# Chunk-pair packing of the block-inverse coupling step in the mixer, with retuned scheduler costs, priorities and engine choices

A Trainium2 kernel in Tile, reviewed for correctness before it was run.

## The reference

~~~python
import jax, jax.numpy as jnp
from jax import lax
import numpy as np
D_MODEL = 1024
BATCH = 1
SEQ = 512
DEPTH = 2
DEC_BATCH = 8
DEC_SEQ = 1
PAST_LEN = 4096
PAGE_SIZE = 128
N_META = 16
HEAD_DIM = 64
D_R = D_MODEL
N_HEADS = D_R // HEAD_DIM
D_C = D_MODEL
CONV_W = 3
LORA_W = 64
LORA_A = 64
LORA_G = 128
D_SHIFT = 3 * D_R + LORA_W + LORA_A + LORA_G
D_PROJ = D_SHIFT + 3 * D_C + 2 * D_MODEL
D_FF = 2816
RMS_EPS = 1e-6
GN_EPS = 64e-5
kernel_name = 'rwkv7_shortconv_macaron_hybrid_step'
def _rmsnorm(x, g):
    xf = x.astype(jnp.float32)
    y = xf * lax.rsqrt(jnp.mean(jnp.square(xf), axis=-1, keepdims=True) + RMS_EPS)
    return (y * g.astype(jnp.float32)).astype(x.dtype)
def _swiglu(x, w_in, w_out):
    gate, up = jnp.split(x @ w_in, 2, axis=-1)
    return (jax.nn.silu(gate) * up) @ w_out
def _wkv_step(S, inp):
    r_t, w_t, k_t, v_t, a_t, b_t = inp
    Sa = jnp.einsum('bhvk,bhk->bhv', S, a_t)
    S = S * w_t[:, :, None, :] + Sa[..., None] * b_t[:, :, None, :] + v_t[..., None] * k_t[:, :, None, :]
    y = jnp.einsum('bhvk,bhk->bhv', S, r_t)
    return S, y
def _mixer(xn, wkv0, shift0, conv0, w_in, mu_shift, w0, w_w2, a0, w_a2, w_g2,
           k_k, k_a, r_k, lnx_w, lnx_b, conv_w, w_o):
    f32 = jnp.float32
    bsz, L, _ = xn.shape
    proj = xn @ w_in
    ps, pc, pg = jnp.split(proj, [D_SHIFT, D_SHIFT + 3 * D_C], axis=-1)
    prev = jnp.concatenate([shift0[:, None, :].astype(ps.dtype), ps[:, :-1]], axis=1)
    xs = (ps + (prev - ps) * mu_shift).astype(f32)
    new_shift = ps[:, -1].astype(shift0.dtype)
    r, k, v, lw, la, lg = jnp.split(
        xs, [D_R, 2 * D_R, 3 * D_R, 3 * D_R + LORA_W, 3 * D_R + LORA_W + LORA_A], axis=-1)
    w_log = -jax.nn.softplus(-(w0.astype(f32) + jnp.tanh(lw) @ w_w2.astype(f32))) - 0.5
    decay = jnp.exp(-jnp.exp(w_log))
    a = jax.nn.sigmoid(a0.astype(f32) + la @ w_a2.astype(f32))
    g = jax.nn.sigmoid(lg) @ w_g2.astype(f32)
    def hs(t):
        return t.reshape(bsz, L, N_HEADS, HEAD_DIM)
    kk = hs(k * k_k.astype(f32))
    kk = kk / jnp.maximum(jnp.sqrt(jnp.sum(jnp.square(kk), axis=-1, keepdims=True)), 1e-12)
    kh = hs(k * (1.0 + (a - 1.0) * k_a.astype(f32)))
    ah, rh, vh, wh = hs(a), hs(r), hs(v), hs(decay)
    seq_in = tuple(jnp.moveaxis(t, 1, 0) for t in (rh, wh, kh, vh, -kk, kk * ah))
    S_T, y = lax.scan(_wkv_step, wkv0.astype(f32), seq_in)
    y = jnp.moveaxis(y, 0, 1)
    mu = jnp.mean(y, axis=-1, keepdims=True)
    var = jnp.mean(jnp.square(y - mu), axis=-1, keepdims=True)
    yn = ((y - mu) * lax.rsqrt(var + GN_EPS)).reshape(bsz, L, D_R) * lnx_w.astype(f32) + lnx_b.astype(f32)
    bonus = (jnp.sum(rh * kh * r_k.astype(f32), axis=-1, keepdims=True) * vh).reshape(bsz, L, D_R)
    y_a = ((yn + bonus) * g).astype(xn.dtype)
    gb, gc, hc = jnp.split(pc, 3, axis=-1)
    u = gc * hc
    u_pad = jnp.concatenate([conv0.astype(u.dtype), u], axis=1)
    z = conv_w[0] * u_pad[:, 0:L] + conv_w[1] * u_pad[:, 1:L + 1] + conv_w[2] * u_pad[:, 2:L + 2]
    new_conv = u_pad[:, -(CONV_W - 1):].astype(conv0.dtype)
    y_b = gb * z
    gate_a, gate_b = jnp.split(pg, 2, axis=-1)
    m = jax.nn.sigmoid(gate_a) * y_a + jax.nn.sigmoid(gate_b) * y_b
    return m @ w_o, S_T.astype(wkv0.dtype), new_shift, new_conv
def _trunk(x, wkv_in, shift_in, conv_in, p):
    new_wkv, new_shift, new_conv = [], [], []
    for l in range(DEPTH):
        x = x + 0.5 * _swiglu(_rmsnorm(x, p['norm_ffn1'][l]), p['ffn1_w_in'][l], p['ffn1_w_out'][l])
        h, s_w, s_s, s_c = _mixer(
            _rmsnorm(x, p['norm_mix'][l]), wkv_in[l], shift_in[l], conv_in[l],
            p['w_in'][l], p['mu_shift'][l], p['w0'][l], p['w_w2'][l], p['a0'][l], p['w_a2'][l],
            p['w_g2'][l], p['k_k'][l], p['k_a'][l], p['r_k'][l], p['lnx_w'][l], p['lnx_b'][l],
            p['conv_w'][l], p['w_o'][l])
        x = x + h
        x = x + 0.5 * _swiglu(_rmsnorm(x, p['norm_ffn2'][l]), p['ffn2_w_in'][l], p['ffn2_w_out'][l])
        new_wkv.append(s_w)
        new_shift.append(s_s)
        new_conv.append(s_c)
    y = _rmsnorm(x, p['norm_final'])
    return y, jnp.stack(new_wkv), jnp.stack(new_shift), jnp.stack(new_conv)
def setup_inputs(seed: int = 0) -> dict:
    key = jax.random.key(seed)
    ks = jax.random.split(key, 28)
    def nrm(k, shape, s):
        return jax.random.normal(k, shape, jnp.float32) * s
    return {
        'x_prompt': nrm(ks[0], (BATCH, SEQ, D_MODEL), 1.0),
        'x_sample': nrm(ks[1], (DEC_BATCH, DEC_SEQ, D_MODEL), 1.0),
        'state_wkv': nrm(ks[2], (DEPTH, DEC_BATCH, N_HEADS, HEAD_DIM, HEAD_DIM), 0.3),
        'state_shift': nrm(ks[3], (DEPTH, DEC_BATCH, D_SHIFT), 1.0),
        'state_conv': nrm(ks[4], (DEPTH, DEC_BATCH, CONV_W - 1, D_C), 1.0),
        'meta_tokens': nrm(ks[5], (N_META, D_MODEL), 1.0),
        'norm_ffn1': 1.0 + nrm(ks[6], (DEPTH, D_MODEL), 0.02),
        'ffn1_w_in': nrm(ks[7], (DEPTH, D_MODEL, 2 * D_FF), D_MODEL ** -0.5),
        'ffn1_w_out': nrm(ks[8], (DEPTH, D_FF, D_MODEL), D_FF ** -0.5),
        'norm_mix': 1.0 + nrm(ks[9], (DEPTH, D_MODEL), 0.02),
        'w_in': nrm(ks[10], (DEPTH, D_MODEL, D_PROJ), D_MODEL ** -0.5),
        'mu_shift': jax.random.uniform(ks[11], (DEPTH, D_SHIFT), jnp.float32),
        'w0': jax.random.uniform(ks[12], (DEPTH, D_R), jnp.float32, minval=-4.0, maxval=1.0),
        'w_w2': nrm(ks[13], (DEPTH, LORA_W, D_R), 0.1 * LORA_W ** -0.5),
        'a0': nrm(ks[14], (DEPTH, D_R), 0.1),
        'w_a2': nrm(ks[15], (DEPTH, LORA_A, D_R), 0.5 * LORA_A ** -0.5),
        'w_g2': nrm(ks[16], (DEPTH, LORA_G, D_R), LORA_G ** -0.5),
        'k_k': 0.85 + nrm(ks[17], (DEPTH, D_R), 0.02),
        'k_a': 1.0 + nrm(ks[18], (DEPTH, D_R), 0.02),
        'r_k': nrm(ks[19], (DEPTH, N_HEADS, HEAD_DIM), 0.1),
        'lnx_w': 1.0 + nrm(ks[20], (DEPTH, D_R), 0.02),
        'lnx_b': nrm(ks[21], (DEPTH, D_R), 0.02),
        'conv_w': nrm(ks[22], (DEPTH, CONV_W, D_C), CONV_W ** -0.5),
        'w_o': nrm(ks[23], (DEPTH, D_MODEL, D_MODEL), D_MODEL ** -0.5),
        'norm_ffn2': 1.0 + nrm(ks[24], (DEPTH, D_MODEL), 0.02),
        'ffn2_w_in': nrm(ks[25], (DEPTH, D_MODEL, 2 * D_FF), D_MODEL ** -0.5),
        'ffn2_w_out': nrm(ks[26], (DEPTH, D_FF, D_MODEL), D_FF ** -0.5),
        'norm_final': 1.0 + nrm(ks[27], (D_MODEL,), 0.02),
    }
def reference(x_prompt, x_sample, state_wkv, state_shift, state_conv, meta_tokens,
              norm_ffn1, ffn1_w_in, ffn1_w_out, norm_mix, w_in, mu_shift, w0, w_w2, a0,
              w_a2, w_g2, k_k, k_a, r_k, lnx_w, lnx_b, conv_w, w_o, norm_ffn2,
              ffn2_w_in, ffn2_w_out, norm_final):
    p = dict(norm_ffn1=norm_ffn1, ffn1_w_in=ffn1_w_in, ffn1_w_out=ffn1_w_out,
             norm_mix=norm_mix, w_in=w_in, mu_shift=mu_shift, w0=w0, w_w2=w_w2, a0=a0,
             w_a2=w_a2, w_g2=w_g2, k_k=k_k, k_a=k_a, r_k=r_k, lnx_w=lnx_w, lnx_b=lnx_b,
             conv_w=conv_w, w_o=w_o, norm_ffn2=norm_ffn2, ffn2_w_in=ffn2_w_in,
             ffn2_w_out=ffn2_w_out, norm_final=norm_final)
    bp = x_prompt.shape[0]
    dt = x_prompt.dtype
    meta = jnp.broadcast_to(meta_tokens.astype(dt)[None], (bp, N_META, D_MODEL))
    xp = jnp.concatenate([meta, x_prompt], axis=1)
    wkv0 = jnp.zeros((DEPTH, bp, N_HEADS, HEAD_DIM, HEAD_DIM), dt)
    shift0 = jnp.zeros((DEPTH, bp, D_SHIFT), dt)
    conv0 = jnp.zeros((DEPTH, bp, CONV_W - 1, D_C), dt)
    yp, p_wkv, p_shift, p_conv = _trunk(xp, wkv0, shift0, conv0, p)
    y_prompt = yp[:, N_META:]
    y_sample, s_wkv, s_shift, s_conv = _trunk(x_sample, state_wkv, state_shift, state_conv, p)
    return (y_prompt, y_sample, p_wkv, p_shift, p_conv, s_wkv, s_shift, s_conv)
_drawn_inputs = setup_inputs
def setup_inputs(seed=0):
    import zlib
    import numpy as np
    out = dict(_drawn_inputs(seed))
    spreads = {}
    factors = {'norm_ffn1': 3.418,
     'w_w2': 6.672,
     'k_k': 84.484,
     'lnx_w': 27.487,
     'lnx_b': 27.08,
     'norm_ffn2': 5.359,
     'norm_final': 30.072,
     'r_k': 4.176}
    for name, (base, spread) in spreads.items():
        noise = np.random.default_rng([zlib.crc32(name.encode()), seed]).standard_normal(out[name].shape)
        drawn = base * np.exp(spread * noise) if base else spread * noise
        out[name] = __import__('jax').numpy.asarray(drawn.astype(out[name].dtype))
    for name, factor in factors.items():
        out[name] = (out[name] * factor).astype(out[name].dtype)
    return out
~~~

## The kernel before

This version passed the check below.

Parts that the change does not touch are left out, as marked.

~~~python
import heapq
from contextlib import ExitStack
import concourse.bass as bass
import concourse.tile as tile
from concourse import mybir
F32 = mybir.dt.float32
F32R = mybir.dt.float32r
AF = mybir.ActivationFunctionType
ALU = mybir.AluOpType
AX = mybir.AxisListType
PSUM = bass.MemoryType.PSUM
DRAM = bass.MemoryType.DRAM
P = 128
DEPTH = 2
NMETA = 16
SEQ = 512
L = NMETA + SEQ
NB = 8
NT = L + NB
H2 = NT // 2
H = L // 2
NB5 = -(-NT // P)
KD = 8
FFT = 22
GROUPS = [(0, 4), (4, 4), (8, 4), (12, 4), (16, 6)]
OPND = ("B11", "T1", "B21", "B22", "T2", "T3", "T4")
NHS = 10
TB = {"t": 4, "u": 3}
C = 48
NC = L // C
HC = C // 2
D = 64
QW = 2 * C + D
MW = QW + 2 * C
NMV = 3
RW = C + D
NH = 16
MIX = [dict(boost={'k': 874, 'v': 2000, 'c': 2000, 'g': -1500, 'f': -1000, 'm': -940, 's': -860, 'i': 2131, 'w': -6000, 'e': 1682, 'h': 765},
            ka=4, gated=[0, 1, 0, 0, 0, 2, 0, 2, 0, 0, 1, 1, 0, 2, 2, 2, 1, 0, 2, 1, 0, 0, 0, 0, 1, 1, 0, 0, 3, 0, 1, 1],
            same=3000, inv=(),
            vector=('ka', 'kh', 'kt', 'm', 'mb', 'rk', 'rnip', 'rt', 's3a', 'sl', 'sw', 'u', 'yl', 'zg')),
       dict(boost={'k': 1457, 'v': -1000, 'c': 2063, 'g': 100, 'f': -5869, 'm': -1268, 's': 1000, 'i': 1498, 'w': 50, 'e': -2663, 'h': -2000},
            ka=4, gated=[0, 3, 0, 0, 1, 0, 0, 1, 1, 0, 2, 2, 1, 0, 0, 1, 0, 1, 1, 2, 1, 1, 1, 1, 1, 1, 1, 0, 0, 0, 1, 0],
            same=3000, inv=(),
            vector=('bv', 'kh', 'kql', 'kt', 'm', 'mb', 'rk', 'rt', 's3a', 'sl', 'u', 'zg'))]
LATE = 4.0
SHARE = 0.7
FIRST = -300
NORM = 1000
SETUP = -60
XB = 100
WB = 2
SQ_V = (7,)
Y_G = (2, 5)
RMS_EPS = 1e-6
GN_EPS = 64e-5
CDEC = 0.6065306597126334
_PC = {}
_o = 0
for _n, _w in (("g1", 8), ("gm", 8), ("g2", 8), ("mu", 26), ("w0", 8), ("a0", 8), ("kk", 8), ("ka", 8),
               ("rk", 8), ("lnw", 8), ("lnb", 8), ("cw", 24)):
    _PC[_n] = (_o, _w)
    _o += _w
NPAR = _o
TABLES = {AF.Exp: 6, AF.Ln: 6, AF.Tanh: 2, AF.Sigmoid: 2, AF.Sqrt: 3, AF.Silu: 18}
ENGINES = ("tensor", "vector", "scalar", "gpsimd", "sync")
class Op:
    __slots__ = ("seq", "eng", "fn", "args", "kw", "cost", "lat", "npred", "succ", "ready", "prio", "tiles", "first",
                 "tab", "cols0", "cols", "pad", "port")
class Slots:
    def __init__(self, pool, bufs, gate):
# ... lines 72 to 75 left out
class Engine:
    def __init__(self, sched, name):
        self.sched, self.name = sched, name
    def __getattr__(self, fn):
        return lambda *a, **k: self.sched.add(self.name, fn, a, k)
class Sched:
    HOPS = {("tensor", "vector"): 0.2, ("tensor", "scalar"): 0.2, ("vector", "tensor"): 0.25, ("scalar", "tensor"): 0.28,
# ... lines 83 to 85 left out
    HOP = 0.2
    DMA_FIXED = 1.8
    LASTING = ("cp", "wp", "dp", "act", "ps")
    DMA_RATE = 3.6e5
    TABLE = 1.3
    TICK, BUSY = 3.4133, 3060
    def __init__(self, tc):
# ... lines 93 to 95 left out
        self.ops, self.acc, self.free, self.slots, self.life = [], {}, {}, {}, {}
        self.same, self.pad, self.port = 0, 0.0, 0.0
        self.tick, self.cols, self.fast = 0, 0.0, False
        self.table, self.end, self.gate, self.dma, self.boost, self.kept, self.coming = None, 0.0, 0.0, 0.0, 0, [], []
# ... lines 100 to 116 left out
    def price(self, eng, fn, out, ins, kw):
        n = self.width(out)
        if fn == "dma_start":
            return 0.48, 4 * n * out.shape[0] / self.DMA_RATE
        if eng == "tensor":
            if fn == "transpose" or kw.get("is_transpose"):
                return n / 1200 + 2e-3, self.HOP
            return (max(n, 256) / 2400 + 12e-3 if ins[0].dtype == F32R else n / 600 + 6e-3), self.HOP
        if eng == "vector":
            if fn == "memset":
                return 8e-3 + n / 960, self.HOP
            if fn == "reciprocal":
                return 0.12 + n * 6.16e-3, self.HOP
            if fn == "tensor_reduce":
                n = self.width(ins[0])
            return (0.15 if len(ins) > 2 else 0.09) + n / 960, self.HOP
        if eng == "scalar":
            psum = any(x.tensor.space == PSUM for x in ins + [out])
            return (0.05 if psum else 0.095) + (0.09 if "scale" in kw else 0) + n / 1200, self.HOP
        return (0.28 + n * 1.7e-3 if fn == "tensor_tensor" else 0.2 + n * 1e-3), self.HOP
    def add(self, eng, fn, args, kw):
        o = Op()
        o.seq, o.eng, o.fn, o.args, o.kw = len(self.ops), eng, fn, args, kw
        out = kw["out"] if "out" in kw else args[0]
        ins = [x for x in list(args) + list(kw.values()) if hasattr(x, "tensor") and x is not out]
        o.cost, o.lat = self.price(eng, fn, out, ins, kw)
        o.tab = TABLES.get(kw.get("func")) if eng == "scalar" else None
        o.pad = self.pad
        o.port = eng == "gpsimd" or eng == "vector" and sum(
            x.tensor.space not in (PSUM, DRAM) and self.width(x) > 1 for x in ins) > 1
        o.succ, o.ready, o.prio, o.first, o.tiles, o.npred = [], 0.0, o.seq - self.boost, [], [], 0
        if eng == "tensor":
            o.cols0 = (o.cost - 12e-3) * 2400
            o.cols = o.cols0 * ins[0].shape[0] / 128
        w = (kw["lhsT"] if "lhsT" in kw else args[1]) if eng == "tensor" else None
        preds, needs, opens = {}, {}, {}
        for ap, wr in [(x, False) for x in ins] + [(out, True)]:
            t = ap.tensor
            if not hasattr(t, "tag_meta"):
# ... lines 156 to 248 left out
    def flush(self):
# ... lines 250 to 257 left out
        for _ in range(len(self.ops)):
            t, e = min((max(self.free.get(e, 0.0), 0.0 if avail[e] else self.wait[e][0][0]), e)
                       for e in ENGINES if avail[e] or self.wait[e])
            while self.wait[e] and self.wait[e][0][0] <= t:
# ... lines 262 to 309 left out
class Build:
    def __init__(self, ctx, tc, io):
        self.ctx, self.tc, self.nc, self.io = ctx, tc, Sched(tc), io
    def consts(self):
        nc, tc = self.nc, self.tc
        cp = self.cp = self.ctx.enter_context(tc.tile_pool(name="cp", bufs=1))
        self.wp = self.ctx.enter_context(tc.tile_pool(name="wp", bufs=2))
        self.dp = self.ctx.enter_context(tc.tile_pool(name="dp", bufs=1, space=DRAM))
        self.psp = self.ctx.enter_context(tc.tile_pool(name="ps", bufs=2, space=PSUM))
# ... lines 319 to 321 left out
        pt = cp.tile([P, DEPTH * NPAR + KD], F32, name="par")
# ... lines 323 to 327 left out
        ct = cp.tile([P, w], F32, name="cst")
        nc.sync.dma_start(out=ct[:, :P], in_=cc[:, :P])
        nc.sync.dma_start(out=ct[:, P:], in_=cc[:, P:w])
        st = self.wp.tile([P, 1024], F32, tag="raw", name="cstr")
        nc.sync.dma_start(out=st[:, :3 * P], in_=cc[:, w:])
        cr = cp.tile([P, 3 * P], F32R, name="cr")
# ... lines 334 to 344 left out
        for n, v in (("eps", RMS_EPS), ("neps", -0.5 * RMS_EPS), ("gneps", GN_EPS)):
            t = cp.tile([P, 1], F32, name="b_" + n)
            nc.vector.memset(t, v)
            self.bias[n] = t
        self.R = cp.tile([P, NT], F32, name="R")
        self.fD = [self.dp.tile([KD, P, L], F32, name=n) for n in ("mbD", "gsD")]
        self.XD = self.dp.tile([KD, P, NT], F32, name="XD")
# ... lines 352 to 354 left out
    def load_split(self, src, n):
# ... lines 356 to 359 left out
        rt = wp.tile([P, 1024], F32, tag="raw", name="raw", **self.one(wp))
        raw = rt[:, :n]
        nc.sync.dma_start(out=raw, in_=src)
        hi = wp.tile([P, 1024], F32R, tag="hi", name="hi")
        nc.scalar.activation(out=hi[:, :n], in_=raw, func=AF.Copy)
        lo = wp.tile([P, 1024], F32R, tag="lo", name="lo")
# ... lines 366 to 368 left out
    def accum(self, name):
        return self.psp.tile([P, 2, 512], F32, tag="ps", name=name)
    def bank(self, name):
        return self.ps2.tile([P, 512], F32, tag="pt", name=name)
    def half(self, acc):
        return acc[:, :, :self.n // 2]
    def evict(self, acc, fn):
        h = self.n // 2
        if isinstance(acc, tuple):
# ... lines 378 to 395 left out
    def rms_sum(self, pool, X, out, gain=None, sq_g=(), add_v=SQ_V, fast=False):
        nc, n = self.nc, self.n
        acc = None
        for k in range(KD):
            sq = pool.tile([P, NT], F32, tag="t", name="sq", bufs=4)[:, :n]
# ... lines 401 to 408 left out
            else:
                if fast and k == KD - 1:
                    wide = pool.tile([P, 1024], F32, tag="S", name="wide", bufs=2)[:, :NB5 * P]
                    nc.gpsimd.memset(wide[:, n:], 1.0)
                    a2 = wide[:, :n]
                else:
                    a2 = pool.tile([P, NT], F32, tag="u", name="sqa", bufs=TB["u"])[:, :n]
# ... lines 416 to 418 left out
    def rms_fast(self, pool, wide, out):
# ... lines 420 to 426 left out
        sm = pool.tile([P, 6, NB5], F32, tag="sm", name="sm", bufs=1)
# ... lines 428 to 434 left out
        dg = pool.tile([P, 1024], F32, tag="S", name="dg", bufs=2)[:, :NB5 * P].rearrange("p (a b) -> p a b", a=NB5)
# ... lines 436 to 444 left out
    def prep(self, pool, X, l, gname, **kw):
        nc, n = self.nc, self.n
        xh, xl = [], []
        for k in range(KD):
            g = self.pcol(l, gname, k)
            xh.append(self.act.tile([P, NT], F32R, tag=f"xh{k}", name="xh")[:, :n])
            xl.append(self.act.tile([P, NT], F32R, tag=f"xl{k}", name="xl")[:, :n])
# ... lines 452 to 455 left out
    def operands(self, sp, X, l, gname):
# ... lines 457 to 460 left out
        for k in range(KD // 2):
            k2 = k + KD // 2
            ta, tb = (sp.tile([P, 1024], F32, tag="S", name=x, bufs=2)[:, :3 * (NT // 2)].rearrange("p (a b) -> p a b", a=3)[:, :, :h]
                      for x in ("ta", "tb"))
            e = sp.tile([P, NT], F32, tag="e", name="e", bufs=2)[:, :n]
# ... lines 466 to 474 left out
            for src, cs, pool, tag in ((ta[:, 0:2, :], ("B11", "T1"), self.act, f"x%s{k2}"), (v2(e), ("B21", "B22"), self.act, f"x%s{k}"),
                                       (tb, ("T2", "T3", "T4"), sp, f"xx%s{k}")):
                m = len(cs)
                hi, lo = (pool.tile([P, m * (NT // 2)], F32R, tag=tag % q, name="x" + q + tag[-1],
# ... lines 479 to 485 left out
    def weight_sums(self, sp, ra, rb):
# ... lines 487 to 489 left out
        def split(src, names, tag=None):
            n = len(names) * q
            if tag:
                hi, lo = (sp.tile([P, q], F32R, tag=tag + x, name="w" + x, bufs=1) for x in "hl")
            else:
                self.nsp += 1
                wp = self.wp2 if self.nsp % 2 else self.wp
                hi, lo = (wp.tile([P, 1024], F32R, tag=t, name=t)[:, :n] for t in ("hi", "lo"))
# ... lines 498 to 502 left out
        s12 = sp.tile([P, 2 * q], F32, tag="S", name="s12", bufs=2)
        s34 = sp.tile([P, 2 * q], F32, tag="S", name="s34", bufs=2)
# ... lines 505 to 512 left out
    def one(self, wp):
        return dict(bufs=1) if wp is self.wp2 else {}
    def pair_weights(self, sp, w1, f, u):
        return self.weight_sums(sp, self.load_raw(w1[f, u]), self.load_raw(w1[f + 1, u]))
    def load_raw(self, src):
        self.nw += 1
        wp = self.wp2 if self.nw % 2 else self.wp
        raw = wp.tile([P, 1024], F32, tag="raw", name="raw", **self.one(wp))
        self.nc.sync.dma_start(out=raw, in_=src)
        return raw
    def ffn(self, sp, X, w1, w2, l, gname, **kw):
        nc, n = self.nc, self.n
        h = n // 2
        V, A, G = nc.vector, nc.scalar, nc.gpsimd
        R = self.R[:, :n]
        hs = {}
        def hsplit(j, src):
            hh, hl = (sp.tile([P, NT], F32R, tag=t, name=t, bufs=NHS)[:, :n] for t in ("hh", "hl"))
# ... lines 531 to 533 left out
        def tmp(tag, name, w=NT):
            return sp.tile([P, w], F32, tag=tag, name=name, bufs=TB[tag])
        xh, xl = [], []
        for k in range(KD):
            g = self.pcol(l, gname, k)
            a, b = (sp.tile([P, NT], F32R, tag=t, name="y" + t, bufs=NHS)[:, :n] for t in ("hh", "hl"))
# ... lines 540 to 589 left out
        def pair(f, u, sink, w=None):
            w = self.pair_weights(sp, w1, f, u) if w is None else w
            x, y, z = (self.bank(t) for t in "xyz")
            s1, s2, s5 = (sp.tile([P, NT // 2], F32, tag="sn", name="sn", bufs=4)[:, :h] for _ in range(3))
# ... lines 594 to 668 left out
        d = sp.tile([P, 1], F32, tag="d", name="d", bufs=1)
# ... lines 670 to 672 left out
    def mixer(self, l, xh, xl, mD):
        tc, nc, io, cst, R = self.tc, self.nc, self.io, self.cst, self.R
        V, G, A, T, S = nc.vector, nc.gpsimd, nc.scalar, nc.tensor, nc.sync
# ... lines 676 to 680 left out
        E = lambda n: V if n in opt['vector'] else G
        with ExitStack() as ctx:
            pp = ctx.enter_context(tc.tile_pool(name=f"mx{l}", bufs=1))
            psp = ctx.enter_context(tc.tile_pool(name=f"mps{l}", bufs=2, space=PSUM))
            dd = ctx.enter_context(tc.tile_pool(name=f"mdr{l}", bufs=2, space=DRAM))
            def tmp(name, n=544, bufs=7):
                return pp.tile([P, n], F32, tag="tA", name=name, bufs=bufs)
            def tmr(name, n=544):
                return pp.tile([P, n], F32R, tag="tA", name=name, bufs=7)
            def tmf(name, n=544):
                return pp.tile([P, n], F32, tag="tF", name=name, bufs=4)
            def tmg(name, n=L):
                return pp.tile([P, n], F32, tag="tG", name=name, bufs=1)
            nc.boost = SETUP
            omu = pp.tile([P, 26], F32, name="omu")
            o, _ = _PC["mu"]
            V.tensor_scalar(out=omu, in0=self.par[l][:, o:o + 26], scalar1=-1.0, scalar2=1.0, op0=ALU.mult, op1=ALU.add)
            nkk = pp.tile([P, 8], F32, name="nkk")
            o, _ = _PC["kk"]
            V.tensor_scalar(out=nkk, in0=self.par[l][:, o:o + 8], scalar1=-1.0, scalar2=None, op0=ALU.mult)
            oka = pp.tile([P, 8], F32, name="oka")
            o, _ = _PC["ka"]
            V.tensor_scalar(out=oka, in0=self.par[l][:, o:o + 8], scalar1=-1.0, scalar2=1.0, op0=ALU.mult, op1=ALU.add)
            def prow(n, w=8):
                o, _ = _PC[n]
                return self.par[l][:, o:o + w]
            sst = pp.tile([P, 2, NB], F32, name="sst")
            S.dma_start(out=sst, in_=io["sshift"][l][:, 24:])
            scv = tmp("scv")[:, :KD * 2 * NB].rearrange("p (a j b) -> p a j b", a=KD, j=2)
            S.dma_start(out=scv, in_=io["sconv"][l])
            NS = pp.tile([P, 26, 1 + NB], F32, name="NS")
            cs0 = pp.tile([P, KD, NB], F32, name="cs0")
            cs1 = tmp("cs1")[:, :KD * NB].rearrange("p (a b) -> p a b", a=KD)
            cw = lambda j: prow("cw", 24)[:, j * 8:(j + 1) * 8]
            b8 = lambda ap: ap.unsqueeze(2).to_broadcast([P, KD, NB])
            G.tensor_tensor(out=cs0, in0=scv[:, :, 0, :], in1=b8(cw(0)), op=ALU.mult)
            G.tensor_tensor(out=cs1, in0=scv[:, :, 1, :], in1=b8(cw(1)), op=ALU.mult)
            G.tensor_tensor(out=cs0, in0=cs0, in1=cs1, op=ALU.add)
            CVP = pp.tile([P, KD, 2], F32, name="CVP")
            CVS = pp.tile([P, KD, 2, NB], F32, name="CVS")
            G.tensor_copy(out=CVS[:, :, 0, :], in_=scv[:, :, 1, :])
            SGA = pp.tile([P, 2, KD, NB], F32, name="SGA")
            GSs = pp.tile([P, KD, NB], F32, name="GSs")
            MBs = pp.tile([P, KD, NB], F32, name="MBs")
            mvs = []
            for i in range(NMV):
                mv = pp.tile([P, 6, MW], F32, name=f"mv{i}")
                G.tensor_copy(out=mv[:, :, 2 * C:QW], in_=cst["id2"].unsqueeze(1).to_broadcast([P, 6, D]))
                mvs.append(mv)
            BK = pp.tile([P, NC, 2 * C], F32, name="BK")
# ... lines 731 to 734 left out
            for i in range(2):
                t = pp.tile([P, NC, 2 * C], F32, name=f"Yd{i}")
                G.memset(t, 0.0)
                yds.append(t)
            off = pp.tile([P, NC, C], F32, name="off")
            G.memset(off, 0.0)
            def mname(c):
                return "mask" if c % 2 == 0 else "mask2"
            def mvc(mv, c):
                o = (c % 2) * 2 * C
# ... lines 745 to 753 left out
            def shift(i, acc, out, sample=None, dup=False):
# ... lines 755 to 759 left out
                n = NT if sample is not None else L
                A.activation(out=t[:, :n], in_=ps[:, 1:1 + n], func=AF.Copy, scale=omu[:, i:i + 1])
                pv, tv = ps[:, 0:L], t[:, :L]
                if dup:
                    pv, tv = g3(pv), g3(tv)
                V.scalar_tensor_tensor(out=out[:, :, 0, :] if dup else out, in0=pv, scalar=pc("mu", i), in1=tv, op0=ALU.mult, op1=ALU.add)
                if dup:
                    A.activation(out=out[:, :, 1, :], in_=out[:, :, 0, :], func=AF.Copy)
                if sample is not None:
                    V.scalar_tensor_tensor(out=sample, in0=sst[:, i - 24, :], scalar=pc("mu", i), in1=t[:, L:NT],
                                           op0=ALU.mult, op1=ALU.add)
            def split_act(src, name):
                h = pp.tile([P, 1, NT], F32R, name=name + "h")
                lo = pp.tile([P, 1, NT], F32R, name=name + "l")
                A.activation(out=h[:, 0, :], in_=src, func=AF.Copy)
                V.tensor_tensor(out=lo[:, 0, :], in0=src, in1=h[:, 0, :].bitcast(F32), op=ALU.subtract)
                return [h[:, 0, :]], [lo[:, 0, :]]
# ... lines 777 to 781 left out
            tw = pp.tile([P, NT], F32R, name="tw")
            ta = pp.tile([P, NT], F32R, name="ta")
            for t, h, lo in ((tw, slice(0, D), slice(D, P)), (ta, slice(D, P), slice(0, D))):
                A.activation(out=t[h, :], in_=xw[h, :NT], func=AF.Copy)
                V.tensor_tensor(out=t[lo, :], in0=xw[h, :NT], in1=t[h, :].bitcast(F32), op=ALU.subtract)
            def lora(hi, lo, c0, t):
                acc = self.accum("acc")
                for i, w in enumerate((hi, lo)):
# ... lines 790 to 798 left out
            SPL = [(0, 6), (6, 11)]
            PCS = [(0, 2, 4), (1, 3, 5), (6, 8, 10), (7, 9)]
            def stage_k(p):
# ... lines 802 to 826 left out
                pe = s["pe"] = pp.tile([P, NC], F32, tag="pe", name="pe", bufs=NMV)
                G.tensor_copy(out=pe.unsqueeze(2), in_=pm[:, :, C:C + 1])
                def chunks(t, o, par):
                    n = 6 - par
                    return t[:, 0:n, o:o + C]
                def halves(ap, par):
                    return ap[:, par::2, :]
                kq = tmp("kq")
# ... lines 835 to 839 left out
                for s0 in range(0, L, H):
                    w = psp.tile([P, 512], F32, tag="wk", name="wn")
# ... lines 842 to 850 left out
                A.activation(out=ip[:, :L], in_=cum[:, :L], func=AF.Exp, scale=CDEC)
                ka = tmp("ka")
                E('ka').tensor_tensor(out=ka[:, :L], in0=k[:, :L], in1=a[:, :L], op=ALU.mult)
                for h in range(2):
                    hs = slice(h * D, (h + 1) * D)
                    V.scalar_tensor_tensor(out=BKv[hs, :, h, :], in0=g3(ka[hs, :L]), scalar=pc("kk", p)[hs],
                                           in1=g3(rn[hs, :L]), op0=ALU.mult, op1=ALU.mult)
                if p > 0:
                    r = tmp("r")
                    shift(p, proj(p), r[:, :L])
                fill(p, 2)
                for par in range(2):
                    E('rt').tensor_tensor(out=chunks(mv, par * (QW - C) + C, par), in0=halves(c3(r[:, :L]), par),
                                    in1=halves(pm[:, :, 1:], par), op=ALU.mult)
                GT = c3(tmp("GT")[:, :L])
                GR = pp.tile([P, NC * RW + 16], F32, tag="GR", name="GR", bufs=NMV)
                V.memset(GR[0:2 * C, NC * RW:], 0.0)
                s["GR"] = GR
                grv = GR[:2 * C, :NC * RW].rearrange("p (c q) -> p c q", c=NC)
                for cs in PCS:
                    n = len(cs)
                    w = psp.tile([P, 512], F32, tag="wk", name="wg")
                    for i, c in enumerate(cs):
                        T.matmul(out=w[:2 * C, i * QW:(i + 1) * QW], lhsT=BK[:, c, :], rhs=mvc(mv, c), start=True, stop=True)
                    wv = w[:2 * C, :n * QW].rearrange("p (c q) -> p c q", c=n)
                    o1, o2, o3 = order(cs[0])
                    sl = slice(cs[0], cs[-1] + 1, 2)
                    V.tensor_tensor(out=GT[:2 * C, sl, :], in0=wv[:, :, o1:o1 + C], in1=cst[mname(cs[0])][:2 * C, o1:o1 + C].unsqueeze(1).to_broadcast([2 * C, n, C]), op=ALU.mult)
                    g0 = min(o2, o3)
                    V.tensor_tensor(out=grv[:, sl, :], in0=wv[:, :, g0:g0 + RW],
                                    in1=cst[mname(cs[0])][:2 * C, g0:g0 + RW].unsqueeze(1).to_broadcast([2 * C, n, RW]), op=ALU.mult)
                td = dd.tile([4, NC, HC, C], F32, tag="td", name="td")
                for g in range(4):
                    S.dma_start(out=td[g].rearrange("c s t -> s c t"), in_=GT[g * HC:(g + 1) * HC])
                NP, HJ = 88, HC // 2
                Ta = pp.tile([P, HC, HC], F32, tag="Ta", name="Ta", bufs=2)
                for q in range(2):
                    for b in range(2):
                        o = (2 * q + b) * 22
                        S.dma_start(out=Ta[o:o + 22], in_=td[2 * b:2 * b + 2, :, :, b * HC:(b + 1) * HC].rearrange("h c s t -> (h c) s t"))
                nc.boost = boost['i']
                X = pp.tile([P, HJ, HC], F32, tag="Xinv", name="Xinv", bufs=2)
                pr = pp.tile([P, HJ * HJ], F32, name="pr")
                I = V if p in opt['inv'] else G
                S.dma_start(out=X[:NP].rearrange("p j t -> p (j t)"), in_=io["xid"])
                for st in range(HC - 1):
                    nj, nt = st // 2 + 1, HC - 1 - st
                    pv = pr[:NP, :nj * nt].rearrange("p (j t) -> p j t", j=nj)
                    I.tensor_tensor(out=pv, in0=Ta[:NP, st, st + 1:].unsqueeze(1).to_broadcast([NP, nj, nt]),
                                    in1=X[:NP, :nj, st:st + 1].to_broadcast([NP, nj, nt]), op=ALU.mult)
                    I.tensor_tensor(out=X[:NP, :nj, st + 1:], in0=X[:NP, :nj, st + 1:], in1=pv, op=ALU.add)
                xd = dd.tile([4, NC, HC, HC], F32, tag="xd", name="xd")
                for q in range(2):
                    S.dma_start(out=xd.rearrange("g c (j q) t -> q (g c) j t", q=2)[q], in_=X[q * 44:(q + 1) * 44])
                Yd = yds[p % 2]
                for g in range(4):
                    rw = slice(g * HC, (g + 1) * HC)
                    S.dma_start(out=Yd[rw, :, rw], in_=xd[g].rearrange("c j t -> j c t"))
                for h in range(2):
                    rw = slice(h * HC, (h + 1) * HC)
                    S.dma_start(out=off[rw, :, rw], in_=td[h, :, :, HC:].rearrange("c s t -> s c t"))
                    S.dma_start(out=Yd[rw, :, C + h * HC:C + (h + 1) * HC], in_=xd[2 + h].rearrange("c j t -> j c t"))
                for c0, c1 in SPL:
                    n = c1 - c0
                    x1, x2 = (pp.tile([P, 6 * C], F32, tag="tH", name=t, bufs=3)[:C, :n * C].rearrange("p (c q) -> p c q", c=n)
                              for t in ("x1", "x2"))
                    def step(fn, out, name):
                        w = psp.tile([P, 512], F32, tag=f"c{p % 2}", name=name, bufs=1)
                        for i in range(n):
                            fn(w[:C, i * C:(i + 1) * C], c0 + i)
                        A.activation(out=out, in_=w[:C, :n * C].rearrange("p (c q) -> p c q", c=n), func=AF.Copy)
                    nc.pad = LATE
                    step(lambda o, c: T.transpose(o, Yd[:C, c, :C], cst["id"][:C, :C]), x1, "w1")
                    nc.pad = 0.0
                    step(lambda o, c: T.matmul(out=o, lhsT=off[:C, c, :], rhs=x1[:, c - c0, :], start=True, stop=True), x2, "w2")
                    step(lambda o, c: T.matmul(out=o, lhsT=x2[:, c - c0, :], rhs=Yd[:C, c, C:], start=True, stop=True),
                         Yd[:C, c0:c1, C:], "w3")
                nc.boost = boost['k']
                kf, kh, rk = a, k, r
                A.activation(out=kf[:, :L], in_=a[:, :L], func=AF.Identity, scale=pc("ka", p), bias=oka[:, p:p + 1])
                E('kh').tensor_tensor(out=kh[:, :L], in0=k[:, :L], in1=kf[:, :L], op=ALU.mult)
                kt = s["kt"] = pp.tile([P, L], F32, tag="kt", name="kt", bufs=2)
                E('kt').tensor_tensor(out=kt, in0=kh[:, :L], in1=ip[:, :L], op=ALU.mult)
                E('rk').tensor_tensor(out=rk[:, :L], in0=r[:, :L], in1=kh[:, :L], op=ALU.mult)
                rkh, rkl = tmr("rkh"), tmr("rkl")
                A.activation(out=rkh[:, :L], in_=rk[:, :L], func=AF.Copy, scale=pc("rk", p))
                V.scalar_tensor_tensor(out=rkl[:, :L], in0=rk[:, :L], scalar=pc("rk", p), in1=rkh[:, :L].bitcast(F32),
                                       op0=ALU.mult, op1=ALU.subtract)
                rs = s["rs"] = pp.tile([P, L], F32, tag="rs", name="rs", bufs=2)
                for s0 in range(0, L, H):
                    w = psp.tile([P, 512], F32, tag="wk", name="wb")
                    self.mm2(w[:, :H], "bo", rkh[:, s0:s0 + H], rkl[:, s0:s0 + H])
                    A.activation(out=rs[:, s0:s0 + H], in_=w[:, :H], func=AF.Copy)
            def stage_v(p):
                nc.boost = boost['v']
                s = pers[p]
                mv = mvs[p % NMV]
                for h in range(2):
                    hs = slice(h * D, (h + 1) * D)
                    V.tensor_copy(out=BKv[hs, :, h, :], in_=g3(s["kt"][hs, :]))
                v = pp.tile([P, 2 * NC, 2, HC], F32, name="v")
                shift(16 + p, proj(16 + p), v, dup=True)
                fill(p, 3)
                P1 = pp.tile([P, NC, QW], F32, tag="P1", name="P1", bufs=2)
                s["P1"] = P1
                for cs in PCS:
                    n = len(cs)
                    w = psp.tile([P, 512], F32, tag="wk", name="wv")
                    for i, c in enumerate(cs):
                        T.transpose(w[:2 * C, i * P:(i + 1) * P], v[:, 2 * c:2 * c + 2].rearrange("p b a t -> p (b a t)"), cst["id"])
                    Vd = pp.tile([P, 3, P], F32, tag="Vd", name="Vd", bufs=2)
                    V.tensor_tensor(out=Vd[:2 * C, :n, :], in0=w[:2 * C, :n * P].rearrange("p (c q) -> p c q", c=n),
                                    in1=cst["mv"][:2 * C].unsqueeze(1).to_broadcast([2 * C, n, P]), op=ALU.mult)
                    w = psp.tile([P, 512], F32, tag="wk", name="wg")
                    for i, c in enumerate(cs):
                        T.matmul(out=w[:2 * C, i * QW:(i + 1) * QW], lhsT=BK[:, c, :], rhs=mvc(mv, c), start=True, stop=True)
                    G2 = pp.tile([P, 3, QW], F32, tag="G2", name="G2", bufs=1)
                    mk = cst[mname(cs[0])][:2 * C].unsqueeze(1).to_broadcast([2 * C, n, QW])
                    V.tensor_tensor(out=G2[:2 * C, :n, :], in0=w[:2 * C, :n * QW].rearrange("p (c q) -> p c q", c=n), in1=mk, op=ALU.mult)
                    w = psp.tile([P, 512], F32, tag="wk", name="wp")
# ... lines 971 to 974 left out
                bv = pp.tile([P, L], F32, tag="bv", name="bv", bufs=2)
                E('bv').tensor_tensor(out=g3(bv), in0=g3(s["rs"]), in1=v[:, :, 0, :], op=ALU.mult)
                s["bv"] = bv
            def chain(p):
# ... lines 979 to 983 left out
                for c in range(NC):
                    o1, o2, o3 = order(c)
                    cq = psp.tile([P, 512], F32, tag=tg, name="cq", bufs=1)
                    rh = pp.tile([P, 2, 2, HC], F32, tag="rh", name="rh", bufs=2)
# ... lines 988 to 998 left out
                    rd = pp.tile([P, P], F32, tag="rd", name="rd", bufs=2)
                    V.tensor_tensor(out=rd[:2 * C], in0=ct[:2 * C, 0:P], in1=cst["mv"][:2 * C], op=ALU.mult)
                    T.matmul(out=ct[:2 * C, P:2 * P], lhsT=Yd[:2 * C, c, :], rhs=rd[:2 * C], **gc)
                    ud = pp.tile([P, P], F32, tag="ud", name="ud", bufs=2)
# ... lines 1003 to 1005 left out
                    sx = pp.tile([P, 2, D], F32, tag="sx", name="sx", bufs=2)
# ... lines 1007 to 1010 left out
                    sd = pp.tile([P, P], F32, tag="sd" + tg, name="sd", bufs=2)
# ... lines 1012 to 1014 left out
            def gnorm(p):
# ... lines 1016 to 1019 left out
                th = lambda name, dt: pp.tile([P, 6 * C], dt, tag="tH", name=name, bufs=3)
                for c0, c1 in SPL:
# ... lines 1022 to 1029 left out
                    w = psp.tile([P, 512], F32, tag=f"c{p % 2}", name="wm", bufs=1)
# ... lines 1031 to 1036 left out
                    w = psp.tile([P, 512], F32, tag=f"c{p % 2}", name="wm", bufs=1)
# ... lines 1038 to 1046 left out
            def gated_parts():
                for p in range(KD):
                    def gated(i, name):
                        nc.boost = boost['f']
                        acc = proj(i, f0)
# ... lines 1052 to 1096 left out
            def stage_m(p):
                nc.boost = boost['m']
                s = pers.pop(p)
                mb = pp.tile([P, NT], F32, tag="mb", name="mb", bufs=1)
                gs = pp.tile([P, NT], F32, tag="gs", name="gs", bufs=1)
# ... lines 1102 to 1108 left out
            def sample():
# ... lines 1110 to 1136 left out
                w = psp.tile([P, 512], F32, tag="wk", name="ws")
                T.matmul(out=w[:, :64], lhsT=cst["bo"], rhs=kq.rearrange("p a b -> p (a b)"), start=True, stop=True)
                rn = t8("rn")
                rnf = rn.rearrange("p a b -> p (a b)")
                V.tensor_scalar(out=rnf, in0=w[:, :64], scalar1=1e-24, scalar2=None, op0=ALU.max)
                V.reciprocal(out=rnf, in_=rnf)
                G.tensor_tensor(out=rn, in0=rn, in1=a_, op=ALU.mult)
                V.scalar_tensor_tensor(out=bb_, in0=na_, scalar=-1.0, in1=rn, op0=ALU.mult, op1=ALU.mult)
                bn = t8("bn")
                G.tensor_tensor(out=bn, in0=r_, in1=kh_, op=ALU.mult)
                G.tensor_tensor(out=bn, in0=bn, in1=b8(prow("rk")), op=ALU.mult)
                w = psp.tile([P, 512], F32, tag="wk", name="ws")
                T.matmul(out=w[:, :64], lhsT=cst["bo"], rhs=bn.rearrange("p a b -> p (a b)"), start=True, stop=True)
                V.tensor_tensor(out=bn, in0=w[:, :64].rearrange("p (a b) -> p a b", a=KD), in1=v_, op=ALU.mult)
                vd = dd.tile([6 * NB, KD * P], F32, tag="vd", name="vd", bufs=1)
                for q in range(2):
                    w = psp.tile([P, 512], F32, tag="wk", name="ws")
                    for i in range(4):
                        T.transpose(w[:48, i * P:(i + 1) * P], V6[:, q * 4 + i].rearrange("p a b -> p (a b)"), cst["id"])
                    vt = tmp("vt")[:, :512]
                    V.tensor_copy(out=vt[:48], in_=w[:48])
                    S.dma_start(out=vd[:, q * 512:(q + 1) * 512], in_=vt[:48])
                VB = tmp("VB")[:, :6 * D].rearrange("p (i d) -> p i d", i=6)
                for i in range(6):
                    S.dma_start(out=VB[:, i, :], in_=vd[i * NB:(i + 1) * NB].rearrange("b (h d) -> (b h) d", d=D))
                SV = 8
                y, sa = sm[1][:, 384:448], sm[1][:, 448:512]
                bv_ = lambda i: VB[:, i, :].unsqueeze(1).to_broadcast([P, SV, D])
                for q in range(D // SV):
                    vs = slice(q * SV, (q + 1) * SV)
                    stf = pp.tile([P, HC * HC], F32, tag="Ta", name="s2", bufs=2)[:, :SV * D]
                    st = stf.rearrange("p (a b) -> p a b", a=SV)
                    S.dma_start(out=stf, in_=io["swkv"][l][:, q * SV * D:(q + 1) * SV * D])
                    t1 = tmp("t1")[:, :SV * D].rearrange("p (a b) -> p a b", a=SV)
                    E('s1').tensor_tensor(out=t1, in0=st, in1=bv_(3), op=ALU.mult)
                    V.tensor_reduce(out=sa[:, vs], in_=t1, op=ALU.add, axis=AX.X)
                    E('sw').tensor_tensor(out=st, in0=st, in1=bv_(0), op=ALU.mult)
                    t2 = tmp("t2")[:, :SV * D].rearrange("p (a b) -> p a b", a=SV)
                    E('s2').tensor_tensor(out=t2, in0=bv_(4), in1=sa[:, vs].unsqueeze(2).to_broadcast([P, SV, D]), op=ALU.mult)
                    E('s2a').tensor_tensor(out=st, in0=st, in1=t2, op=ALU.add)
                    t3 = tmp("t3")[:, :SV * D].rearrange("p (a b) -> p a b", a=SV)
                    E('s3').tensor_tensor(out=t3, in0=bv_(1), in1=VB[:, 2, vs].unsqueeze(2).to_broadcast([P, SV, D]), op=ALU.mult)
                    E('s3a').tensor_tensor(out=st, in0=st, in1=t3, op=ALU.add)
                    S.dma_start(out=io["o_sswkv"][l][:, q * SV * D:(q + 1) * SV * D], in_=stf)
                    t4 = tmp("t4")[:, :SV * D].rearrange("p (a b) -> p a b", a=SV)
                    E('s4').tensor_tensor(out=t4, in0=st, in1=bv_(5), op=ALU.mult)
                    V.tensor_reduce(out=y[:, vs], in_=t4, op=ALU.add, axis=AX.X)
                yd = dd.tile([NB, KD * P], F32, tag="yd", name="yd", bufs=1)
                S.dma_start(out=yd.rearrange("b (h d) -> (b h) d", d=D), in_=y)
                w = psp.tile([P, 512], F32, tag="wk", name="ws")
                for q in range(2):
                    yb = tmp("yb")
                    S.dma_start(out=yb[:NB, :512], in_=yd[:, q * 512:(q + 1) * 512])
                    for i in range(4):
                        j = q * 4 + i
                        T.transpose(w[:, j * NB:(j + 1) * NB], yb[:NB, i * P:(i + 1) * P], cst["id"][:NB, :NB])
                ys = t8("ys")
                f = lambda ap: ap.rearrange("p a b -> p (a b)")
                V.tensor_copy(out=f(ys), in_=w[:, :64])
                w = psp.tile([P, 512], F32, tag="wk", name="ws")
                T.matmul(out=w[:, :64], lhsT=cst["cen"], rhs=f(ys), start=True, stop=True)
                A.activation(out=f(ys), in_=w[:, :64], func=AF.Copy)
                sq = t8("sq")
                A.activation(out=f(sq), in_=f(ys), func=AF.Square)
                w = psp.tile([P, 512], F32, tag="wk", name="ws")
                T.matmul(out=w[:, :64], lhsT=cst["bo64"], rhs=f(sq), start=True, stop=True)
                A.activation(out=f(sq), in_=w[:, :64], func=AF.Ln, bias=self.bias["gneps"])
                A.activation(out=f(sq), in_=f(sq), func=AF.Exp, scale=-0.5)
# ... lines 1205 to 1213 left out
            def merged(p):
# ... lines 1215 to 1220 left out
                h = self.act.tile([P, NT], F32R, tag=f"xh{p}", name="mh")[:, :n]
                lo = self.act.tile([P, NT], F32R, tag=f"xl{p}", name="ml")[:, :n]
# ... lines 1223 to 1283 left out
    def build(self):
# ... lines 1285 to 1287 left out
        self.act = self.ctx.enter_context(tc.tile_pool(name="act", bufs=1))
        mD = [self.dp.tile([KD, P, L], F32, name=f"mD{l}") for l in range(DEPTH)]
        for l in range(DEPTH + 1):
            with ExitStack() as ctx:
                sp = ctx.enter_context(tc.tile_pool(name=f"ff{l}", bufs=3))
                self.ps2 = ctx.enter_context(tc.tile_pool(name=f"fps{l}", bufs=4, space=PSUM))
                self.wp2 = ctx.enter_context(tc.tile_pool(name=f"fw{l}", bufs=WB))
                X = sp.tile([P, KD, NT], F32, name="X", bufs=1)
# ... lines 1296 to 1323 left out
CONSTS = [("ones", 128), ("id", 128), ("id2", 64), ("mask", QW), ("mask2", QW), ("mv", 128), ("rst", L),
# ... lines 1325 to 1354 left out
_OUTS = {
# ... lines 1356 to 1408 left out
def kernel(**inputs):
# ... lines 1410 to 1414 left out
    for n, a in layout({k: np.asarray(v) for k, v in inputs.items()}).items():
        arrays["in_" + n] = a
        io[n] = nc.dram_tensor("in_" + n, a.shape, mybir.dt.from_np(a.dtype), kind="ExternalInput").ap()
    for n, s in _OUTS.items():
        io[n] = nc.dram_tensor("out_" + n, s, F32, kind="ExternalOutput").ap()
# ... lines 1420 to 1425 left out
~~~

## The change

The off-diagonal block X0·off·X1 of each chunk's inverse was computed per chunk with 48-row transposes and matmuls. This version stacks two neighbouring chunks on 96 partitions, so six transposes and two passes of six matmuls replace eleven of each. The second diagonal block moves to a new zero-filled block-diagonal buffer `xb`, and the top-right part of `Yd` in even chunks briefly holds the odd chunk's X0. The space comes from giving `Ta` one buffer and letting the sample path alternate between `Ta` and `xb`; the list scheduler's cost model and tuning tables are refreshed to match.

~~~diff
--- before.py
+++ after.py
@@ -34,16 +34,16 @@
 MW = QW + 2 * C
 NMV = 3
 RW = C + D
 NH = 16
-MIX = [dict(boost={'k': 874, 'v': 2000, 'c': 2000, 'g': -1500, 'f': -1000, 'm': -940, 's': -860, 'i': 2131, 'w': -6000, 'e': 1682, 'h': 765},
-            ka=4, gated=[0, 1, 0, 0, 0, 2, 0, 2, 0, 0, 1, 1, 0, 2, 2, 2, 1, 0, 2, 1, 0, 0, 0, 0, 1, 1, 0, 0, 3, 0, 1, 1],
+MIX = [dict(boost={'k': 881, 'v': 2000, 'c': 2536, 'g': -1500, 'f': -433, 'm': -940, 's': -867, 'i': 2060, 'w': -5747, 'e': 1919, 'h': 765},
+            ka=4, gated=[1, 1, 0, 0, 0, 1, 0, 3, 0, 0, 1, 1, 0, 1, 2, 2, 1, 0, 2, 1, 0, 0, 0, 0, 1, 1, 0, 0, 3, 0, 1, 1],
+            same=30, inv=(),
+            vector=('ka', 'kh', 'kt', 'm', 'mb', 'rk', 'rnip', 'rt', 's3a', 'sw', 'u', 'yl', 'zg')),
+       dict(boost={'k': 2160, 'v': -1000, 'c': 3279, 'g': 59, 'f': -5869, 'm': -1268, 's': 979, 'i': 1538, 'w': 84, 'e': -2993, 'h': -2000},
+            ka=4, gated=[0, 3, 0, 1, 1, 0, 0, 1, 1, 0, 2, 2, 1, 0, 0, 1, 0, 1, 0, 2, 2, 1, 1, 0, 1, 1, 0, 0, 0, 0, 2, 0],
             same=3000, inv=(),
-            vector=('ka', 'kh', 'kt', 'm', 'mb', 'rk', 'rnip', 'rt', 's3a', 'sl', 'sw', 'u', 'yl', 'zg')),
-       dict(boost={'k': 1457, 'v': -1000, 'c': 2063, 'g': 100, 'f': -5869, 'm': -1268, 's': 1000, 'i': 1498, 'w': 50, 'e': -2663, 'h': -2000},
-            ka=4, gated=[0, 3, 0, 0, 1, 0, 0, 1, 1, 0, 2, 2, 1, 0, 0, 1, 0, 1, 1, 2, 1, 1, 1, 1, 1, 1, 1, 0, 0, 0, 1, 0],
-            same=3000, inv=(),
-            vector=('bv', 'kh', 'kql', 'kt', 'm', 'mb', 'rk', 'rt', 's3a', 'sl', 'u', 'zg'))]
+            vector=('bv', 'kh', 'kt', 'm', 'mb', 'rk', 'rt', 's3a', 'sl', 'u', 'zg'))]
 LATE = 4.0
 SHARE = 0.7
 FIRST = -300
 NORM = 1000
@@ -119,17 +119,19 @@
         if fn == "dma_start":
             return 0.48, 4 * n * out.shape[0] / self.DMA_RATE
         if eng == "tensor":
             if fn == "transpose" or kw.get("is_transpose"):
-                return n / 1200 + 2e-3, self.HOP
-            return (max(n, 256) / 2400 + 12e-3 if ins[0].dtype == F32R else n / 600 + 6e-3), self.HOP
+                return n / 1200 + 35e-3, self.HOP
+            return (max(n, 256) / 2400 + 12e-3 if ins[0].dtype == F32R else max(n / 600 + 6e-3, 0.14)), self.HOP
         if eng == "vector":
             if fn == "memset":
                 return 8e-3 + n / 960, self.HOP
             if fn == "reciprocal":
                 return 0.12 + n * 6.16e-3, self.HOP
             if fn == "tensor_reduce":
                 n = self.width(ins[0])
+            if fn == "tensor_tensor_scan":
+                n *= 2
             return (0.15 if len(ins) > 2 else 0.09) + n / 960, self.HOP
         if eng == "scalar":
             psum = any(x.tensor.space == PSUM for x in ins + [out])
             return (0.05 if psum else 0.095) + (0.09 if "scale" in kw else 0) + n / 1200, self.HOP
@@ -735,10 +737,12 @@
             for i in range(2):
                 t = pp.tile([P, NC, 2 * C], F32, name=f"Yd{i}")
                 G.memset(t, 0.0)
                 yds.append(t)
-            off = pp.tile([P, NC, C], F32, name="off")
+            off = pp.tile([P, 6, 2 * C], F32, name="off")
+            xb = pp.tile([P, 6, 2 * C], F32, name="xb")
             G.memset(off, 0.0)
+            G.memset(xb, 0.0)
             def mname(c):
                 return "mask" if c % 2 == 0 else "mask2"
             def mvc(mv, c):
                 o = (c % 2) * 2 * C
@@ -882,9 +886,9 @@
                 td = dd.tile([4, NC, HC, C], F32, tag="td", name="td")
                 for g in range(4):
                     S.dma_start(out=td[g].rearrange("c s t -> s c t"), in_=GT[g * HC:(g + 1) * HC])
                 NP, HJ = 88, HC // 2
-                Ta = pp.tile([P, HC, HC], F32, tag="Ta", name="Ta", bufs=2)
+                Ta = pp.tile([P, HC, HC], F32, tag="Ta", name="Ta", bufs=1)
                 for q in range(2):
                     for b in range(2):
                         o = (2 * q + b) * 22
                         S.dma_start(out=Ta[o:o + 22], in_=td[2 * b:2 * b + 2, :, :, b * HC:(b + 1) * HC].rearrange("h c s t -> (h c) s t"))
@@ -906,26 +910,34 @@
                 for g in range(4):
                     rw = slice(g * HC, (g + 1) * HC)
                     S.dma_start(out=Yd[rw, :, rw], in_=xd[g].rearrange("c j t -> j c t"))
                 for h in range(2):
-                    rw = slice(h * HC, (h + 1) * HC)
-                    S.dma_start(out=off[rw, :, rw], in_=td[h, :, :, HC:].rearrange("c s t -> s c t"))
-                    S.dma_start(out=Yd[rw, :, C + h * HC:C + (h + 1) * HC], in_=xd[2 + h].rearrange("c j t -> j c t"))
+                    S.dma_start(out=Yd[h * HC:(h + 1) * HC, 0:NC - 1:2, C + h * HC:C + (h + 1) * HC], in_=xd[h, 1::2].rearrange("c j t -> j c t"))
+                for par in range(2):
+                    n = 6 - par
+                    for h in range(2):
+                        rw = slice(par * C + h * HC, par * C + (h + 1) * HC)
+                        S.dma_start(out=off[rw, :n, rw], in_=td[h, par::2, :, HC:].rearrange("c s t -> s c t"))
+                        S.dma_start(out=xb[rw, :n, rw], in_=xd[2 + h, par::2].rearrange("c j t -> j c t"))
+                x1, x2 = (pp.tile([P, 6 * C], F32, tag="tH", name=t, bufs=3) for t in ("x1", "x2"))
+                kp = lambda i: 2 * C if 2 * i + 1 < NC else C
+                def step(fn, out, name):
+                    w = psp.tile([P, 512], F32, tag=f"c{p % 2}", name=name, bufs=1)
+                    for i in range(6):
+                        fn(w[:kp(i), i * C:(i + 1) * C], i, kp(i))
+                    A.activation(out=out[:2 * C, :5 * C], in_=w[:2 * C, :5 * C], func=AF.Copy)
+                    A.activation(out=out[:C, 5 * C:], in_=w[:C, 5 * C:6 * C], func=AF.Copy)
+                nc.pad = LATE
+                step(lambda o, i, m: T.transpose(o, Yd[:C, 2 * i, :m], cst["id"][:C, :C]), x1, "w1")
+                nc.pad = 0.0
+                step(lambda o, i, m: T.matmul(out=o, lhsT=off[:m, i, :m], rhs=x1[:m, i * C:(i + 1) * C], start=True, stop=True), x2, "w2")
                 for c0, c1 in SPL:
                     n = c1 - c0
-                    x1, x2 = (pp.tile([P, 6 * C], F32, tag="tH", name=t, bufs=3)[:C, :n * C].rearrange("p (c q) -> p c q", c=n)
-                              for t in ("x1", "x2"))
-                    def step(fn, out, name):
-                        w = psp.tile([P, 512], F32, tag=f"c{p % 2}", name=name, bufs=1)
-                        for i in range(n):
-                            fn(w[:C, i * C:(i + 1) * C], c0 + i)
-                        A.activation(out=out, in_=w[:C, :n * C].rearrange("p (c q) -> p c q", c=n), func=AF.Copy)
-                    nc.pad = LATE
-                    step(lambda o, c: T.transpose(o, Yd[:C, c, :C], cst["id"][:C, :C]), x1, "w1")
-                    nc.pad = 0.0
-                    step(lambda o, c: T.matmul(out=o, lhsT=off[:C, c, :], rhs=x1[:, c - c0, :], start=True, stop=True), x2, "w2")
-                    step(lambda o, c: T.matmul(out=o, lhsT=x2[:, c - c0, :], rhs=Yd[:C, c, C:], start=True, stop=True),
-                         Yd[:C, c0:c1, C:], "w3")
+                    w = psp.tile([P, 512], F32, tag=f"c{p % 2}", name="w3", bufs=1)
+                    for c in range(c0, c1, 2):
+                        i, m = c // 2, kp(c // 2)
+                        T.matmul(out=w[:C, (c - c0) * C:(c - c0) * C + m], lhsT=x2[:m, i * C:(i + 1) * C], rhs=xb[:m, i, :m], start=True, stop=True)
+                    A.activation(out=Yd[:C, c0:c1, C:], in_=w[:C, :n * C].rearrange("p (c q) -> p c q", c=n), func=AF.Copy)
                 nc.boost = boost['k']
                 kf, kh, rk = a, k, r
                 A.activation(out=kf[:, :L], in_=a[:, :L], func=AF.Identity, scale=pc("ka", p), bias=oka[:, p:p + 1])
                 E('kh').tensor_tensor(out=kh[:, :L], in0=k[:, :L], in1=kf[:, :L], op=ALU.mult)
@@ -1163,9 +1175,9 @@
                 y, sa = sm[1][:, 384:448], sm[1][:, 448:512]
                 bv_ = lambda i: VB[:, i, :].unsqueeze(1).to_broadcast([P, SV, D])
                 for q in range(D // SV):
                     vs = slice(q * SV, (q + 1) * SV)
-                    stf = pp.tile([P, HC * HC], F32, tag="Ta", name="s2", bufs=2)[:, :SV * D]
+                    stf = (xb.rearrange("p a b -> p (a b)") if q % 2 else pp.tile([P, HC * HC], F32, tag="Ta", name="s2", bufs=1))[:, :SV * D]
                     st = stf.rearrange("p (a b) -> p a b", a=SV)
                     S.dma_start(out=stf, in_=io["swkv"][l][:, q * SV * D:(q + 1) * SV * D])
                     t1 = tmp("t1")[:, :SV * D].rearrange("p (a b) -> p a b", a=SV)
                     E('s1').tensor_tensor(out=t1, in0=st, in1=bv_(3), op=ALU.mult)
~~~

## The check

The check is the build for the chip, then a run in the instruction-level simulator with its race detector on. The run must end, and the outputs must be finite and agree with the reference within bounds. The ways it can end:

A. it passes
B. a data race: two accesses to the same memory (SBUF, PSUM or DRAM) that nothing orders, a PSUM bank conflict among them
C. a semaphore race: a wait that different increments can meet, or an increment or clear that is not ordered with a wait and can change what the wait sees
D. deadlock or hang: instructions wait on each other for ever, whether the build finds the cycle, the simulator stops, or the run times out
E. NaN or inf turns up in an output or on the way
F. wrong values: finite, but they differ from the reference by more than the check allows
G. a read of memory that was never written or still holds another tile's data, or an access out of bounds
H. the build refuses the kernel: no space, an operand or instruction that the hardware rules do not allow, or a check of the builder such as low-precision accumulation
I. the chip stops the program with an error

## The review, before the run

**Pairing algebra.** Here C=48, HC=24 and NC=11.
- `Yd[..., 0:NC-1:2, C + h*HC:...]` selects chunks 0,2,4,6,8. The source `xd[h, 1::2]` selects 1,3,5,7,9. That is five against five.
- `Yd[:C, 2i, :m]` is therefore [X0(2i) | X0(2i+1)]. Its transpose is `[m, 48]`, with rows (par, h, s).
- `off[rw, :n, rw]` has n=6 for par 0 and n=5 for par 1, matching `par::2` over 11 chunks. Its rows use the same (par, h, s) order.
- `lhsT=off[:m, i, :m]` against `x1` gives (X0·off)ᵀ for both chunks, stacked.
- The last product with `xb[:m, i, :m]` gives both results side by side, because `xb` is block diagonal in (par, h).

**Odd tail.** For i=5, `kp` returns 48.
- The transpose and both products use only 48 rows.
- Evictions are split into `w[:2*C, :5*C]` and `w[:C, 5*C:6*C]`, so unwritten PSUM rows 48–95 of the last column block are never read.
- In the second `SPL` group, c=10 lands at columns 192–240, which equals n·C for n=5.

**Zeros that must survive.**
- `off` and `xb` are memset once, and the DMAs in `stage_k` write only diagonal blocks.
- Cross-head entries of `Yd[:C, :, C:]` come out of w3 as sums of finite·0. They are still zero when `yds[p % 2]` comes round again.
- The temporary X0 in even chunks is overwritten by w3, since the two `SPL` ranges cover all 11 chunks before `chain` uses them.

**xb as sample staging.** This is the place that deserves the least trust.
- Odd q writes 512 of the 576 columns on all partitions, which destroys the zeros. A later `stage_k` in the same layer would then mix chunks.
- `sample` works on the r, k and v of all 16 heads. Those projections sit in `stage_k(7)` and `stage_v(7)`, so its trace position must follow the last w3 read of `xb`.
- WAR tracking on the persistent tile then holds back the load. `mixer` allocates and clears `xb` afresh for the next layer.

**Buffers in flight.**
- `Ta` with one buffer: both uses state `bufs=1`. Each tile dies once its inversion or sample slice ends, so the next first write waits without a cycle.
- `tH` now takes two tiles per `stage_k` instead of four, within three slots.
- PSUM tag `c{p % 2}` with one buffer goes w1, w2, w3, w3, each evicted before the next. The one-bank tile uses at most 288 of 512 columns.
- Each matmul is its own start/stop group, so clearing written-bits loses no accumulation. An eviction of five blocks near the sixth write is serialised by same-bank tracking.

**Space.** `off` grows from 2112 to 2304 bytes per partition, `xb` adds 2304 and `Ta` gives back 2304. The net is +192 bytes. Adding the visible mixer-time tiles gives about 212,000 bytes before, against 212,992 (the roughly 208 KiB the Trainium skill's SBUF page calls usable). That is tight, with hidden constants unknown, but it appears to fit.

**Operands and engines.**
- Matmul and ScalarE operands start at partition 0. Starts at 24 and 72 are used only by DMAs. Access patterns are three-dimensional on both sides.
- `sl` (layer 0) and `kql` (layer 1) move to GpSimd. A PSUM operand there would be refused. Both go through the switchable `E(...)` selector, and `kql` already ran on GpSimd in layer 0. The source of `sl` is not visible.

**Tuning tables.** Each `gated` list still sums to 24 over 32 entries. Costs, boosts and `same` affect only emission order; recorded dependencies still hold.

**Numerics.** These are the same fp32 products with added exact zeros, so no tolerance concern.

Chances: A 80, B 3, C 1, D 4, E 1, F 4, G 2, H 5, I 0.

Forecast: A

## The result

The version passed the check. It also gave the right result on a Trainium2 chip.

## Which parts matter

Each of these was run through the same check:

- the change without its part at lines 886 to 886 (from `Ta = pp.tile([P, HC, HC], F32, tag="Ta", name="Ta", bufs=2)`) of the kernel before: was refused by the build ("AssertionError: In a pool, same tags must have the same bufs, align_bytes and offset, but bufs 1 != 2 or align_bytes 32 != 32 or offset None != None for Ta /   line 1434, in kernel: Build(ctx, tc, io).build() /   line 1335, in build: m = self.mixer(l, xh, xl, mD[l])")
- the change without its part at lines 910 to 1167 (from `rw = slice(h * HC, (h + 1) * HC)`) of the kernel before: was refused by the build ("IndexError: index 6 for dimension 1 is out of range [0, 6) for [128, 6, 96]. Note bass does not support negative indexing. /   line 1232, in mixer: stage_k(0) /   line 929, in stage_k: step(lambda o, c: T.matmul(out=o, lhsT=off[:C, c, :], rhs=x1[:, c - c0, :], start=True, stop=True), x2, "w2")")

## Why

The version holds because the packed algebra agrees on one row order, the zeros it depends on are kept, and, by the evidence of the passing values, the reuse of `xb` comes after its last reader in the same layer.

**Row order.** With C=48 and NC=11, `Yd[h * HC:(h + 1) * HC, 0:NC - 1:2, ...]` names chunks 0, 2, 4, 6, 8, and `xd[h, 1::2]` names 1, 3, 5, 7, 9. So `Yd[:C, 2 * i, :m]` is X0(2i) beside X0(2i+1). Its transpose has rows in the order parity, head, row. `off` and `xb` both use `rw = slice(par * C + h * HC, par * C + (h + 1) * HC)`, which is that order. `off[:m, i, :m]` then gives the transposed product X0·off for both chunks, and the product with `xb[:m, i, :m]` puts the two results side by side. Swapping parity and head in one of the two buffers would have given finite wrong values (not run).

**Zeros.** The DMAs in `stage_k` fill only the 24-wide diagonal blocks of `off` and `xb`; the rest comes from `G.memset(off, 0.0)` and `G.memset(xb, 0.0)`. Without the second memset, the last product would read bytes of `xb` that nothing had written (not run). In `Yd[:C, :, C:]` the cross-head entries are sums of finite values times zero, so they are zero when the buffer returns. The odd chunk's X0 parked there is overwritten by w3, whose ranges (0, 6) and (6, 11) cover every chunk.

**Odd tail.** For i=5, `kp` gives 48. The eviction is split into `out[:2 * C, :5 * C]` and `out[:C, 5 * C:]`. A single 96-row eviction of six blocks would have included PSUM rows that this step never writes (not run).

**`xb` in the sample path.** Slices q = 1, 3, 5, 7 overwrite 512 of its 576 columns, which destroys the zeros. A `stage_k` that read `xb` later in that layer would have mixed neighbouring chunks. The calls of `sample` and `stage_k` are left out of the code above. The passing values are the evidence that the order is safe. Tile's dependency tracking orders each slice's load behind the accesses to the same tile that the kernel's own `Sched` emits before it; most of the code by which `Sched` fixes that order is left out. The next layer opens a new `pp` pool and clears a new `xb`.

**`Ta` with one buffer.** The next `Ta` tile gets its slot only after the previous one is released. The run ended, so no wait closed a cycle. Restoring `bufs=2` in `stage_k` alone was refused with "In a pool, same tags must have the same bufs", because the sample path asks for one.

**`off` and its users.** Restoring the old code of the changes at lines 910 to 1167, the sample path's `stf` line included, with `off` at `[P, 6, 2 * C]`, was refused with "index 6 for dimension 1 is out of range [0, 6) for [128, 6, 96]". The old loop indexes `off` by chunk, the new one by pair.

**Space.** `off` grows by 192 bytes per partition, `xb` costs 2304 and `Ta` returns 2304. The build accepted the total.

**Not settled.** Whether two `Ta` slots at both sites would still fit was not run. No run isolates the `memset` of `xb`, the split eviction, the cost changes or the engine moves. The source of `sl` is also left out; the pass only shows that its move to GpSimd was accepted.

## On a chip

A simulator pass alone leaves open whether the overlaps that real timing produces stay clean. The Trainium skill, in "PSUM — Partial Sum Buffer", reports that two engines meeting in one bank and quadrant can get wrong data, near the edge of the overlap even without an error. Here the reported Trainium2 run gave the right result; how many runs that covers is not shown.

## The review in hindsight

The forecast was right. The deciding step was to write out the row order of the transpose, `off` and `xb` with C=48 and NC=11, and then to follow which zeros each DMA and each w3 eviction leaves alone.

The review rightly picked `xb` as the place to doubt, since the sample slices destroy its zeros. Its conclusion that `sample` follows the last read of `xb` was an inference from the data that `sample` needs. The call order is in lines left out, so nothing printed could confirm it before the run.

The total of about 212,000 bytes was, as the review said, a sum over visible tiles with hidden constants unknown, while the net change of +192 bytes is exact. One statement was firmer than its basis: that `sl` and `kql` go through `E(...)` was read from the names in the `vector` lists, because their instructions are left out too. This did not affect the outcome.

## What to carry to other kernels

When a shared buffer changes its indexing or a tag changes its `bufs`, change every user with it: both partial reversions here were refused by the build, one for a mismatched tag and one for an index past the new shape. When work is packed block-diagonally, write the row order of each operand with real numbers and check that the blocks no DMA fills are cleared and stay zero. When such a buffer is lent to another stage, find its last reader first, because dependency tracking orders the accesses but does not restore the zeros.
